# A change to a kernel

A Trainium2 kernel in raw Bass. Each change is traced through the code before it is run; then its result is given, and at the end why.

## The inputs

From the reference program:

~~~python
D_MODEL = 1024
BATCH = 1
SEQ = 256
DEPTH = 1
CHUNK = 64
Q_BLOCK = 128
N_MEM = 256
MIX_WIDTH = D_MODEL
FOX_WIDTH = MIX_WIDTH // 2
HGRN_WIDTH = MIX_WIDTH - FOX_WIDTH
FOX_HEAD_DIM = 64
FOX_HEADS = FOX_WIDTH // FOX_HEAD_DIM
HGRN_KEY_DIM = 128
HGRN_HEADS = HGRN_WIDTH // HGRN_KEY_DIM
HGRN_VAL_DIM = HGRN_WIDTH // HGRN_HEADS
X_HEADS = 4
X_HEAD_DIM = D_MODEL // X_HEADS
D_FF = 4 * D_MODEL
EPS = 1e-6
SPLITS = (FOX_WIDTH, FOX_WIDTH, FOX_WIDTH, FOX_HEADS, HGRN_WIDTH, HGRN_WIDTH, HGRN_WIDTH, HGRN_WIDTH)
IN_COLS = sum(SPLITS)
MEM_TOKENS = 256
N_MEM_HEADS = 4
DH_MEM = 128
MEM_WIDTH = N_MEM_HEADS * DH_MEM
N_DIFF_HEADS = 8
DH_DIFF = 64
DIFF_Q_WIDTH = N_DIFF_HEADS * 2 * DH_DIFF
DIFF_V_WIDTH = N_DIFF_HEADS * 2 * DH_DIFF
POOL_WINDOWS = (2, 4, 8, 16)
POOL_GROUPS = len(POOL_WINDOWS)
POOL_GROUP_WIDTH = 128
POOL_WIDTH = POOL_GROUPS * POOL_GROUP_WIDTH
N_BRANCHES = 3
D_FF_2 = 2816
CONV_WIDTH = 3
NORM_EPS = 1e-6
_drawn_inputs = setup_inputs
def setup_inputs(seed=0):
    out = dict(first_inputs(seed))
    for name, value in second_inputs(seed + 1).items():
        if name != "x":
            out[name + "_2"] = value
    return out
def setup_inputs(seed=0):
    import zlib
    import numpy as np
    out = dict(_drawn_inputs(seed))
    spreads = {}
    factors = {'norm_mix_g': 2.892,
     'hgrn_lb_logits': 8.0,
     'hgrn_norm_g': 5.323,
     'norm_x_g': 8.0,
     'norm_mem_g': 8.0,
     'lambda_q1_2': 64.0,
     'lambda_k1_2': 3.225,
     'lambda_q2_2': 22.04,
     'norm_mem_2': 8.0,
     'conv_b_2': 3.411,
     'norm_ff_g': 8.0,
     'lambda_k2_2': 8.0,
     'subln_g_2': 8.0,
     'pool_scale_2': 8.0}
    for name, (base, spread) in spreads.items():
        noise = np.random.default_rng([zlib.crc32(name.encode()), seed]).standard_normal(out[name].shape)
        drawn = base * np.exp(spread * noise) if base else spread * noise
        out[name] = __import__('jax').numpy.asarray(drawn.astype(out[name].dtype))
    for name, factor in factors.items():
        out[name] = (out[name] * factor).astype(out[name].dtype)
    return out
~~~

## The kernel

This version passes the check below. Parts that the changes do not touch are left out, as marked.

~~~python
from contextlib import ExitStack
import concourse.bass as bass
from concourse import mybir
F32 = mybir.dt.float32
F32R = mybir.dt.float32r
U32 = mybir.dt.uint32
BF16 = mybir.dt.bfloat16
ALU = mybir.AluOpType
ACT = mybir.ActivationFunctionType
AX = mybir.AxisListType.X
P = 128
D = 1024
KT = D // P
T = 256
TT = T // P
FOX = 512
# ... lines 17 to 29 left out
PAD = 16
def plan(w):
    slabs, first = [], {}
    def cols(name, wt, c0, n, nk=8, c=256, evac="act", k0=0):
        first[name] = len(slabs)
        for j in range(n):
            ap = wt[k0 * P:(k0 + nk) * P, c0 + j * c:c0 + (j + 1) * c].rearrange("(k p) c -> p k c", p=P)
            slabs.append(("T", ap, nk, c, evac))
    def half(name, wt, c0, n, evac="act"):
        first[name] = len(slabs)
# ... lines 40 to 44 left out
        first[name] = len(slabs)
# ... lines 46 to 53 left out
    cols("fk", wi, 512, 2)
    half("fv", wi, 1024, 1)
    half("gi", wi, 2568, 1)
    half("gg", wi, 3080, 1, evac="dve")
    cols("xk", w["w_xkv"], 0, 4)
    half("xv", w["w_xkv"], D, 2)
    cols("km", w["w_mem_kv_2"], 0, 2)
# ... lines 61 to 76 left out
    rows("w3", w["w_out_2"], 4)
# ... lines 78 to 83 left out
def two_blocks(nc, w, out):
    w = dict(w)
    for k in ("x", "mem", "mem_2", "w_in", "w_out", "w_xq", "w_xkv", "w_xo", "w1", "w2", "w_in_2", "w_attn_branch_2",
              "w_pool_branch_2", "w_mem_kv_2", "w_mem_branch_2", "w_out_2", "w_up_2", "w_down_2"):
        w[k] = w[k][0]
    slabs, first = plan(w)
    NS = len(slabs)
# ... lines 91 to 95 left out
    landed = [0] * NS
    for n in range(NS):
        landed[n] = (landed[n - RING] if n >= RING else 0) + (16 if n < first["cv"] else 32)
    with ExitStack() as ctx:
# ... lines 100 to 111 left out
        xn = sb("xn", [P, TT, D])
# ... lines 113 to 118 left out
        dg = sb("dg", [P, TT, P])
        ss = sb("ss", [P, 10, 2, 2])
        rs = sb("rs", [P, 10, 2])
# ... lines 122 to 127 left out
        with ExitStack() as st:
            xkT = sb("xkT", [P, KT, T], at=st)
            xv = sb("xv", [P, TT, D], at=st)
            with ExitStack() as r1:
# ... lines 132 to 134 left out
                gi = sb("gi", [P, TT, FOX], at=r1)
                gg = sb("gg", [P, TT, FOX], at=r1)
# ... lines 137 to 143 left out
                mhi = sb("mhi", [P, KT, T], F32R, at=r1)
                mlo = sb("mlo", [P, KT, T], F32R, at=r1)
# ... lines 146 to 178 left out
        with ExitStack() as r5:
            gpost = sb("gpost", [P, D], at=r5)
# ... lines 181 to 189 left out
        acc = ctx.enter_context(nc.psum_tensor("acc", [P, 2, TT, 512], F32))
        names = ["norm_mix_g", "norm_x_g", "norm_mem_g", "norm_ff_g", "norm_mix_pre_2", "norm_mem_2", "norm_ffn_pre_2"]
        C = {n: 8 * i + (8 if i else 0) for i, n in enumerate(names)}
        C["pool_scale_2"], C["lb"], C["hgrn_norm_g"], C["subln_g_2"], C["conv_b_2"] = 64, 8, 68, 69, 70
        C["conv_w_2"] = 114
# ... lines 195 to 201 left out
        pw_in, gfin_in, gpost_in, gpost2_in, stored = (sem(n) for n in "pw_in gfin_in gpost_in gpost2_in stored".split())
# ... lines 203 to 205 left out
        nrm = sems("nrm", "src ss rs dg")
        part_done = sem("part_done")
        fil = sems("fil", "t hi lo")
        hg = sems("hg", "sig f ln b sq qs d e z prod merged out sq2 ss rs rec rd gsig gg kk")
# ... lines 210 to 216 left out
        lamx, oss, ors, gx, gates_ready, h_ready, post_made = (
            sem(n) for n in "lamx oss ors gx gates_ready h_ready post_made".split())
        mix = sems("mix", "f hi lo")
        cvs = sems("cvs", "base tap1 y gelu f hi lo")
        FILL, g0 = {}, 0
        for name, n in (("x", 4), ("mem", 4), ("mem2", 4), ("rec", 2), ("h1", 4), ("h2", 4), ("x2", 4), ("a", 4), ("h4", 4)):
            FILL[name] = (g0, n)
            g0 += n
        NORM = {n: i for i, n in enumerate(["x", "mem", "mem2", "h1", "h2", "h3", "x2", "mix", "h4", "end"])}
        SRC = {n: 4 * i for i, n in enumerate(["h1", "h2", "h3", "x2", "h4", "end"])}
        SS = {n: 4 * i for i, n in enumerate(["x", "mem", "mem2", "h1", "h2", "h3", None, "mix", "h4", "end"])}
        RS = {n: 2 * i for i, n in enumerate(["x", "mem", "mem2", "h1", "h2", "h3", "mix", "h4", "end"])}
        DG = {n: 2 * i for i, n in enumerate(["x", "mem", "mem2", "h1", "h2", "x2", "h4"])}
        PARTS = {first[n] + k - 1: 3 * i for i, (n, k) in enumerate((("wo", 4), ("xo", 4), ("w2", 16), ("w3", 4), ("wd", NT2 // 2)))}
# ... lines 231 to 237 stand in the diff
            return SRC["h3"] + 2 * q + 1 + (name == "x2") if name in ("h3", "x2") else SRC[name] + q + 1
        def wait_quarter(engine, n, q):
            if q < 3:
                engine.wait_ge(part_done, PARTS[n] + q + 1)
            else:
                engine.wait_ge(slab_done, n + 1)
        LEVELS = 9
        def slab(t, n, nk):
            return t[:, n % RING, :nk * slabs[n][3]].rearrange("p (k c) -> p k c", k=nk)
        def fill_bank(name, g):
            b = BANKS[name][(g - FILL[name][0]) % len(BANKS[name])]
            return tb[:, b, :] if b < 4 else acc[:, (b - 4) // 2, b % 2, :]
# ... lines 250 to 253 left out
        def quarter(t, q):
            tt, c = QUARTERS[q]
            return t[:, tt, c * 512:c * 512 + 512]
# ... lines 257 to 263 left out
        def _(sp):
            def load(n, src=None, wait=None):
                if n >= RING:
                    sp.wait_ge(lo_ready, n - RING + 1 if wait is None else wait)
                _, ap, nk, c, _ = slabs[n]
                dst, src = slab(raw, n, nk), ap if src is None else src
                if n < first["cv"]:
                    sp.dma_start(dst, src).then_inc(raw_landed[n % RING], 16)
                    return
                for part in range(2):
                    if len(src.shape) == 4:
                        d, s = dst[:, :, part * P:part * P + P], src[:, :, part, :]
                    else:
                        d, s = dst[:, part, :], src[:, part, :]
# ... lines 278 to 287 left out
            for n in names[1:]:
                sp.dma_start(fs[C[n]:C[n] + 8, 0, 0:P], w[n].rearrange("a (k p) -> (a k) p", p=P)).then_inc(rows_in, 16)
# ... lines 290 to 312 left out
            for n in range(first["cv"] + 21, NS):
                load(n)
        @block.gpsimd
        def _(pool):
# ... lines 317 to 321 left out
            def select(t, pattern, base, chan, op, fill):
                link(pool.affine_select(out=t, in_=t, compare_op=op, fill=fill, base=base, pattern=pattern,
# ... lines 324 to 333 left out
            def rms(name):
                k = NORM[name]
                for t in range(TT):
                    pool.wait_ge(nrm["ss"], SS[name] + 2 * t + 2)
                    link(pool.tensor_scalar(rs[:, k, t:t + 1], ss[:, k, t, 0:1], ss[:, k, t, 1:2], EPS, ALU.add, ALU.add))
                    pool.tensor_tensor(rs[:, k, t:t + 1], rs[:, k, t:t + 1], half_neg[:, 0:1], ALU.pow).then_inc(nrm["rs"], 1)
            def rms_twice(name):
                k = NORM[name]
                for t in range(TT):
                    pool.wait_ge(nrm["ss"], SS[name] + 4 * t + 4)
                    m, both = rs[:, k, t:t + 1], rs[:, k + 1, t:t + 1]
                    pool.tensor_tensor(both, ss[:, k + 1, t, 0:1], ss[:, k + 1, t, 1:2], ALU.add)
                    link(pool.tensor_scalar(m, ss[:, k, t, 0:1], ss[:, k, t, 1:2], EPS, ALU.add, ALU.add))
                    link(pool.tensor_scalar(both, m, EPS, both, ALU.mult, ALU.add))
                    pool.tensor_tensor(rs[:, k:k + 2, t], rs[:, k:k + 2, t], half_neg[:, 0:2], ALU.pow).then_inc(nrm["rs"], 1)
# ... lines 349 to 357 left out
            pool.wait_ge(fil["t"], FILL["x"][0] + 4)
            pool.dma_start(xn[:, :, :], w["mem"].rearrange("(t p) c -> p t c", p=P)).then_inc(mem_in, 16)
            rms("mem")
            pool.wait_ge(fil["t"], FILL["mem"][0] + 4)
            pool.dma_start(xn[:, :, :], w["mem_2"].rearrange("(t p) c -> p t c", p=P)).then_inc(mem2_in, 16)
            rms("mem2")
# ... lines 364 to 371 left out
            pool.wait_ge(hg["ss"], 1)
            link(pool.tensor_scalar(small[:, 8:16], small[:, 0:8], 1.0 / P, EPS, ALU.mult, ALU.add))
            pool.tensor_tensor(small[:, 8:16], small[:, 8:16], half_neg[:, 0:8], ALU.pow).then_inc(hg["rs"], 1)
# ... lines 375 to 392 left out
            for g, win in enumerate(POOL_W):
                src, width, b = upad[:, g, :], 1, 0
                while width < win:
                    dst = uw[:, b, :]
                    link(pool.tensor_tensor(dst[:, PAD:], src[:, PAD:], src[:, PAD - width:PAD + T - width], ALU.add))
                    src, width, b = dst, 2 * width, 1 - b
                n = win - 1
                dst = uw[:, b, :]
                pool.tensor_scalar(dst[:, PAD + n:], src[:, PAD + n:], 1.0 / win, 0.0, ALU.mult, ALU.add)
                link(pool.tensor_tensor(dst[:, PAD:PAD + n], src[:, PAD:PAD + n], rcnt[:, 0:n], ALU.mult))
                link(pool.tensor_tensor(upad[:, g, PAD:], dst[:, PAD:], upad[:, g, PAD:], ALU.subtract))
            pool.sem_inc(pl["ready"], 1)
            pool.wait_ge(oss, 1)
            link(pool.tensor_scalar(small[:, 32:48], small[:, 16:32], 1.0 / P, EPS, ALU.mult, ALU.add))
            pool.tensor_tensor(small[:, 32:48], small[:, 32:48], half_neg[:, :], ALU.pow).then_inc(ors, 1)
            pool.wait_ge(df["scores"], 8)
            pool.dma_start(gpost[:, :], w["norm_mix_post_2"].broadcast_to([P, D])).then_inc(gpost_in, 16)
            rms("mix")
            rms("h4")
            pool.dma_start(gpost[:, :], w["norm_ffn_post_2"].broadcast_to([P, D])).then_inc(gpost2_in, 16)
            rms("end")
        @block.tensor
        def _(pe):
# ... lines 416 to 419 left out
            def split_ready(n, value=None):
                pe.wait_ge(hi_ready, n + 1 if value is None else value)
                pe.wait_ge(lo_ready, n + 1 if value is None else value)
# ... lines 423 to 427 left out
            def t_slab(n, hi, lo, bank, value=None, fresh=None):
# ... lines 429 to 431 left out
                for c in range(slabs[n][3] // P):
                    o = tb[:, bank + c // 2, (c % 2) * T:(c % 2) * T + T]
                    for k in range(nk):
                        if fresh and c == 0 and k % 2 == 0:
                            pe.wait_ge(fil["lo"], FILL[fresh][0] + k // 2 + 1)
# ... lines 437 to 439 left out
            def half_slab(n, hi, lo, k0, pair):
                split_ready(n)
                b_hi, b_lo = slab(whi, n, 4), slab(wlo, n, 4)
                for t in range(TT):
                    o = acc[:, pair, t, :]
                    for k in range(4):
                        a = (k0 + k, slice(t * P, t * P + P))
                        last = mm3(o, hi[:, a[0], a[1]], lo[:, a[0], a[1]], b_hi[:, k, :], b_lo[:, k, :],
                                   k0 + k == 0, k0 + k == 7)
                last.then_inc(slab_done, 1)
            def row_slab(n, hi, lo, k0, nk_all):
                split_ready(n)
                b_hi, b_lo = slab(whi, n, 2), slab(wlo, n, 2)
                for t in range(TT):
                    for c in range(2):
                        o = acc[:, c, t, :]
                        for k in range(2):
                            a = slice(t * P, t * P + P)
                            last = mm3(o, hi[:, k0 + k, a], lo[:, k0 + k, a], b_hi[:, k, c * 512:c * 512 + 512],
                                       b_lo[:, k, c * 512:c * 512 + 512], k0 + k == 0, k0 + k == nk_all - 1)
                        if n in PARTS and (t, c) != (1, 1):
                            last.then_inc(part_done, 1)
                last.then_inc(slab_done, 1)
            def fill_rows(name, src):
                g0, n = FILL[name]
                for g in range(g0, g0 + n):
                    if g - g0 >= len(BANKS[name]):
                        pe.wait_ge(fil["lo"], g - 1)
                    o = fill_bank(name, g)
                    for k in range(2):
                        for t in range(TT):
# ... lines 471 to 492 stand in the diff
                pe.wait_ge(fil["lo"], g0 + n)
            def keep_clock(n):
                for _ in range(n):
                    pe.transpose(tb[:, 3, 0:P], ident[:, :], ident[:, :])
            pe.wait_ge(consts_ready, 1)
            pe.wait_ge(first_rows_in, 32)
            pe.transpose(acc[:, 0, 0, 0:16], fs[0:16, 0, 0:P], ident[0:16, 0:16]).then_inc(cols_t, 1)
            for t in range(TT):
                pe.wait_ge(x_in[t], 16)
            fill_norm("x", h)
            A = first["gf"]
            for n in range(A, first["fv"]):
                if n >= 2:
                    emptied(n - 2)
                if n == 1:
                    pe.wait_ge(fil["lo"], 4)
                t_slab(n, xhi, xlo, n % 2, fresh=None if n else "x")
                if n == 1:
                    pe.wait_ge(rows_in, 16 * 12)
                    pe.transpose(acc[:, 0, 1, 0:NC0], fs[0:NC0, 0, 0:P], ident[0:NC0, 0:NC0])
                    for i in range(2):
                        last = pe.transpose(acc[:, 0, 1, NC0 + 66 * i:NC0 + 66 * i + 66], fs[0:66, 0, P * (i + 1):P * (i + 2)],
                                            ident[0:66, 0:66])
# ... lines 516 to 526 stand in the diff
            def fox_scores(i):
                if i == 0:
                    emptied(first["fk"] + 1)
                    pe.wait_ge(fx["F"], 1)
                    pe.wait_ge(fil["lo"], FILL["mem"][0] + 4)
                pe.wait_ge(fox["read"], i) if i else None
                p0, c = (i % 2) * 64, i // 2
                for o, s, t in ((tb[:, 2, 0:P], P, 0), (tb[:, 2, P:384], T, 1)):
                    pe.matmul(o, ident[:, i:i + 1].broadcast_to([P, P]), negF[:, 0:s], start=True, stop=False)
# ... lines 536 to 554 left out
            def hg_products(m):
                if m == 0:
                    pe.wait_ge(hg["kk"], 2)
                    pe.wait_ge(hg["qs"], 2)
                    emptied(first["gi"] + 1)
# ... lines 560 to 577 left out
            def hg_out():
                pe.wait_ge(hg["merged"], LEVELS)
                for i in range(HG_H):
                    v = slice(i * P, i * P + P)
                    pe.matmul(acc[:, 1, 0, v], am[:, i, :], gi[:, 0, v], start=True, stop=True)
                    pe.matmul(acc[:, 1, 1, v], am[:, 8 + i, :], gi[:, 0, v], start=True, stop=False)
                    last = pe.matmul(acc[:, 1, 1, v], am[:, 4 + i, :], gi[:, 1, v], start=False, stop=True)
                last.then_inc(hg["out"], 1)
            filled("mem")
            B = first["xk"]
            for i in range(12):
                n = B + i
                if i == 8:
# ... lines 591 to 593 left out
                    fill_norm("mem2", xn)
                elif i == 9:
                    filled("mem2")
                if n < first["xv"]:
                    emptied(n - 2 if i >= 2 else first["fk"] + i)
                    t_slab(n, mhi, mlo, n % 2)
                elif n < first["km"]:
                    if i == 4:
                        emptied(first["gg"] + 1)
                    elif i == 6:
                        emptied(first["xv"] + 1)
                    half_slab(n, mhi, mlo, 4 * (i % 2), 0)
                elif n < first["vm"]:
                    t_slab(n, mhi, mlo, n % 2, fresh="mem2" if i == 8 else None)
                else:
                    if i == 10:
                        emptied(first["xv"] + 3)
                    half_slab(n, mhi, mlo, 4 * (i % 2), 0)
# ... lines 612 to 618 left out
                elif i == 8:
# ... lines 620 to 622 left out
                elif i == 9:
                    hg_out()
                elif i == 11:
                    pe.wait_ge(hg["rec"], 1)
                    fill_rows("rec", dz[:, 1, :].rearrange("p (t c) -> p t c", t=TT))
# ... lines 628 to 630 left out
            for j in range(4):
                if j == 2:
                    filled("rec")
                row_slab(first["wo"] + j, xhi, xlo, 2 * j, 8)
            emptied(first["km"] + 1)
            fill_norm("h1", h)
# ... lines 637 to 662 left out
            for j in range(4):
# ... lines 664 to 672 left out
                elif j == 2:
# ... lines 674 to 689 left out
            fill_norm("h2", h)
# ... lines 691 to 708 left out
            pe.wait_ge(nrm["src"], SRC["x2"] + 4)
            fill_norm("x2", xn)
            for n in range(first["qd"], first["vd"]):
                if n >= first["qd"] + 2:
                    emptied(n - 2)
                elif n == first["qd"] + 1:
# ... lines 715 to 748 left out
            def mem_scores(i):
                if i:
                    pe.wait_ge(me["exp"], i)
                else:
                    emptied(first["qm"] + 1)
                for t in range(TT):
                    last = pe.matmul(acc[:, 1, 0, t * T:t * T + T], qmT[:, i, t * P:t * P + P], kmT[:, i, :], start=True, stop=True)
                last.then_inc(me["scores"], 1)
# ... lines 757 to 769 left out
                for mt in range(TT):
                    last = pe.matmul(acc[:, 0, 1, 0:T], vm[:, mt, i * P:i * P + P], mpt[:, mt * T:mt * T + T],
                                     start=mt == 0, stop=mt == 1)
                last.then_inc(me["pv"], 1)
            for i in range(16):
                n = first["up"] + i
                emptied(n - 2 if i >= 2 else first["kd"] + 2 + i)
                t_slab(n, xhi, xlo, n % 2)
                if 1 <= i <= 8:
# ... lines 779 to 787 stand in the diff
                if 10 <= i <= 13:
                    mem_values(i - 10)
                if 9 <= i <= 12:
                    mem_transpose(i - 9)
                if i == 14:
                    pe.wait_ge(me["pvlo"], 4)
                    pe.wait_ge(pw_in, 16)
                    pe.wait_ge(pl["ready"], 1)
                    for g in range(4):
# ... lines 797 to 806 left out
            fill_rows("a", xn)
# ... lines 808 to 817 left out
            for j in range(4):
                pe.wait_ge(mix["lo"], j + 1)
                row_slab(first["w3"] + j, yhi, ylo, 2 * j, 8)
            emptied(first["ab"] + 3)
            keep_clock(28)
            fill_norm("h4", h)
            t_loop("cv", 7, "h4")
# ... lines 825 to 827 left out
            pe.wait_ge(dve_emptied, dve_evacs[first["w3"] + 3])
# ... lines 829 to 832 left out
        def _(act):
# ... lines 834 to 838 left out
            def hi(n, value=None):
                if n >= NS:
                    return
                if value is None:
# ... lines 843 to 857 left out
            def sumsq(name, src, quarters=range(4), of=None, counted=None):
                k = NORM[name]
                for q in quarters:
                    if of is not None:
                        wait_quarter(act, of, q)
                    elif name in SRC:
                        act.wait_ge(nrm["src"], src_count(name, q))
                    count = SS[name] + q if counted is None else counted
                    if count:
                        act.wait_ge(nrm["ss"], count)
# ... lines 868 to 876 stand in the diff
                        kt = k0 + (g - g0) * 2 + k
                        c = gain if shared else gain + kt
                        last = act.activation(dst[:, kt, :], o[:, k * T:k * T + T], ACT.Copy, scale=cols[:, c:c + 1])
                    last.then_inc(fil["hi"], 1)
            act.dma_start(fs[0:8, 0, 0:P], w["norm_mix_g"].rearrange("a (k p) -> (a k) p", p=P)).then_inc(first_rows_in, 16)
            act.dma_start(fs[8:16, 0, 0:P], w["hgrn_lb_logits"].rearrange("a (k p) -> (a k) p", p=P)).then_inc(first_rows_in, 16)
            act.wait_ge(consts_ready, 1)
            act.activation(small[:, 63:64], half_neg[:, 0:1], ACT.Sigmoid)
            for t in range(TT):
# ... lines 886 to 889 left out
            fill("x", xhi, C["norm_mix_g"])
# ... lines 891 to 898 left out
            for j in range(2):
# ... lines 900 to 902 left out
                if j == 0:
                    act.wait_ge(mem_in, 16)
                    sumsq("mem", xn)
            act.wait_ge(hg["kk"], 2)
            act.activation(bb[:, :], dz[:, 0, :], ACT.Ln).then_inc(hg["ln"], 1)
            act.wait_ge(fx["z"], 1)
            link(act.activation(am[0:8, 2, :], am[0:8, 0, :], ACT.Exp, scale=-1.0))
            link(act.activation(am[0:8, 3, :], am[0:8, 1, :], ACT.Exp, scale=-1.0))
            act.activation(am[0:8, 2:4, :], am[0:8, 2:4, :], ACT.Ln, bias=1.0).then_inc(fx["l"], 1)
            hi(first["ff"] + RING)
# ... lines 913 to 919 stand in the diff
                hi(n + RING)
            for j in range(2):
# ... lines 922 to 930 stand in the diff
                n = first[name] + 1
                hi(n - 1 + RING)
                empty(n, dst[:, :, :], ACT.Copy, acc[:, j, :, :]).then_inc(act_emptied, 1)
                hi(n + RING)
            n = first["gg"] + 1
            hi(n - 1 + RING)
            empty(n, gg[:, :, :], ACT.Sigmoid, acc[:, 0, :, :]).then_inc(hg["gsig"], 1)
            hi(n + RING)
            def fox_exp(i):
# ... lines 940 to 961 left out
            for i in range(12):
                n = B + i
                if i == 8:
                    fill("mem2", mhi, C["norm_mem_2"])
                if n < first["xv"]:
                    empty(n, xkT[:, 2 * i:2 * i + 2, :], ACT.Copy, tbank(n)).then_inc(act_emptied, 1)
                elif n < first["km"]:
# ... lines 969 to 971 left out
                elif n < first["vm"]:
                    j = n - first["km"]
                    empty(n, kmT[:, 2 * j:2 * j + 2, :], ACT.Copy, tbank(n)).then_inc(act_emptied, 1)
                elif i == 11:
# ... lines 976 to 987 left out
                elif i == 8:
                    fox_hi(7)
                elif i == 9:
                    act.wait_ge(hg["out"], 1)
                    act.activation(dz[:, 1, :], acc[:, 1, :, :], ACT.Square).then_inc(hg["sq2"], 1)
                elif i == 11:
                    fill("rec", xhi, C["hgrn_norm_g"], k0=4, shared=True)
# ... lines 995 to 997 left out
            fill("h1", xhi, C["norm_x_g"])
# ... lines 999 to 1015 left out
            for j in range(4):
# ... lines 1017 to 1021 left out
                elif j == 2:
# ... lines 1023 to 1036 left out
            fill("h2", xhi, C["norm_ff_g"])
            for j in (2, 3):
                hi(first["xo"] + j + RING)
            def relu_step(bank, done, j, dst):
                act.wait_ge(slab_done, done)
                act.activation(ru[:, :], tb[:, bank, :], ACT.Relu).then_inc(act_emptied, 1)
            def relu_hi(dst, sq_count):
                act.wait_ge(ffn["sq"], sq_count)
                act.activation(dst, sq[:, :], ACT.Copy).then_inc(ffn["hi"], 1)
# ... lines 1046 to 1060 left out
            for q in range(4):
                sumsq("h3", h, [q], counted=SS["h3"] + 2 * q)
                sumsq("x2", xn, [q], counted=SS["h3"] + 2 * q + 1)
            fill("x2", xhi, C["norm_mix_pre_2"])
# ... lines 1065 to 1093 left out
            def diff_out(i):
                act.wait_ge(df["pv"], i + 1)
                for t in range(TT):
                    last = act.activation(xn[:, t, i * P:i * P + P], acc[:, 0, 1, t * P:t * P + P], ACT.Copy, scale=rden[:, 0, t:t + 1])
# ... lines 1098 to 1112 left out
            for i in range(16):
                n = first["up"] + i
                if i < 2:
                    dst = upad[:, 2 * i:2 * i + 2, PAD:]
                    empty(n, dst, ACT.Copy, tbank(n).rearrange("p (k t) -> p k t", k=2)).then_inc(act_emptied, 1)
                elif i < 4:
# ... lines 1119 to 1139 left out
                if i == 14:
                    act.wait_ge(pl["mm"], 1)
                    for g in range(4):
                        c = C["pool_scale_2"] + g
# ... lines 1144 to 1146 left out
            fill("a", xhi, C["subln_g_2"], shared=True)
# ... lines 1148 to 1150 left out
            def mix_hi(j):
                act.wait_ge(mix["f"], j + 1)
                act.activation(yhi[:, 2 * j:2 * j + 2, :], mixf[:, :], ACT.Copy).then_inc(mix["hi"], 1)
# ... lines 1154 to 1156 left out
            for j in range(2):
                hi(first["w3"] + j + RING)
            sumsq("mix", acc, of=first["w3"] + 3)
            sumsq("h4", h)
            fill("h4", xhi, C["norm_ffn_pre_2"])
            for j in (2, 3):
                hi(first["w3"] + j + RING)
            def conv_base(b, done, j):
                act.wait_ge(slab_done, done)
                for g in range(2):
                    a = C["conv_w_2"] + 2 * 44 + g * NT2
                    c = C["conv_b_2"] + g * NT2
# ... lines 1169 to 1191 left out
            sumsq("end", acc, of=NS - 1)
            for q, (t, c) in enumerate(QUARTERS):
                act.wait_ge(nrm["src"], SRC["end"] + q + 1)
                act.dma_start(out[0, t * P:t * P + P, c * 512:c * 512 + 512], quarter(h, q)).then_inc(stored, 16)
            act.wait_ge(stored, 64)
        @block.vector
        def _(dve):
# ... lines 1199 to 1203 left out
            def lo(n, value=None):
                if n >= NS:
                    return
                dve.wait_ge(hi_ready, n + 1 if value is None else value)
                m = slabs[n][2] * slabs[n][3]
                dve.tensor_tensor(wlo[:, n % RING, :m], raw[:, n % RING, :m], whi[:, n % RING, :m].bitcast(F32),
                                  ALU.subtract).then_inc(lo_ready, 1)
            def loop_lo(i, n):
                lo(n, i * RING + (n + 1))
            def diagonals(name, tiles=(0, 1)):
                k, by = NORM[name], "h3" if name == "x2" else name
                if DG[name] and tiles[0] == 0:
                    g0, n = FILL[[m for m in DG if DG[m] == DG[name] - 2][0]]
                    dve.wait_ge(fil["t"], g0 + n)
# ... lines 1218 to 1226 stand in the diff
                        kt = k0 + (g - g0) * 2 + k
                        c = gain if shared else gain + kt
                        last = dve.scalar_tensor_tensor(dst[:, kt, :], o[:, k * T:k * T + T], cols[:, c:c + 1],
                                                        dst_hi[:, kt, :].bitcast(F32), ALU.mult, ALU.subtract)
                    last.then_inc(fil["lo"], 1)
            def tbank(n):
                return tb[:, n % 2, :]
            def residual(n, name):
                for q in range(4):
                    if q == 3:
                        diagonals(name, (0,))
                    wait_quarter(dve, n, q)
                    t, c = QUARTERS[q]
                    dve.tensor_tensor(quarter(h, q), acc[:, c, t, :], quarter(h, q), ALU.add).then_inc(nrm["src"], 1)
                dve.wait_ge(nrm["src"], SRC[name] + 4)
# ... lines 1242 to 1245 left out
            diagonals("x")
            dve.wait_ge(cols_ready, 1)
            dve.tensor_tensor(small[:, 48:52], cols[:, C["lb"]:C["lb"] + 4], cols[:, C["lb"] + 4:C["lb"] + 8],
                              ALU.subtract).then_inc(lb_ready, 1)
            lo(0)
            fill("x", xhi, xlo, C["norm_mix_g"])
# ... lines 1252 to 1257 left out
            dve.tensor_reduce(den[:, 3, 0:2], fpt[:, 1, 0:128].rearrange("p (a c) -> p a c", a=2), AX, ALU.add)\
                .then_inc(lamx, 1)
            dve.wait_ge(lb_ready, 2)
            link(dve.tensor_scalar(small[:, 48:52], small[:, 52:56], -1.0, 1.0, ALU.mult, ALU.add))
            A = first["gf"]
            for j in range(2):
                dve.wait_ge(act_emptied, act_evacs[A + j])
                for i in range(2):
                    s = slice(j * 512 + i * T, j * 512 + i * T + T)
                    hd = 2 * j + i
                    last = dve.tensor_scalar(dz[:, 0, s], dz[:, 0, s], small[:, 48 + hd:49 + hd], small[:, 52 + hd:53 + hd],
                                             ALU.mult, ALU.add)
                link(last)
                s = slice(j * 512, j * 512 + 512)
                link(dve.tensor_scalar(kk[:, s], dz[:, 0, s], -1.0, 1.0, ALU.mult, ALU.add))
                dve.tensor_scalar(dz[:, 0, s], dz[:, 0, s], LN_MIN, None, ALU.max).then_inc(hg["kk"], 1)
                lo(A + j + RING)
            for j in range(2):
# ... lines 1276 to 1282 left out
                if j == 0:
                    diagonals("mem")
# ... lines 1285 to 1292 left out
            link(dve.tensor_scalar(zf, tb[0:8, n % 2, 0:T], small[0:8, 59:60], None, ALU.add))
# ... lines 1294 to 1299 left out
            for s in range(8):
                last = dve.tensor_tensor_scan(dz[:, 0, s * P:s * P + P], bb[:, s * P:s * P + P], dz[:, 1, 0:P], 0.0,
                                              ALU.add, ALU.add)
            link(last)
            link(dve.tensor_copy(bb[:, :], dz[:, 0, :]))
            lo(first["ff"] + RING)
            dve.wait_ge(fx["l"], 1)
            lf = am[0:8, 2:4, :].rearrange("p a c -> p (a c)")
            link(dve.tensor_tensor(zf, lf, mz, ALU.subtract))
            dve.tensor_tensor_scan(negF[0:8, :], zf, am[0:8, 8:10, :].rearrange("p a c -> p (a c)"), 0.0, ALU.add, ALU.add)\
                .then_inc(fx["F"], 1)
# ... lines 1311 to 1322 stand in the diff
                    dve.wait_ge(hg["prod"], m - 1)
                z, b = lvl_view(dz[:, m % 2, :], m), lvl_view(bb[:, :], m)
                half = 1 << (m - 1)
                if m == LEVELS - 1:
                    mid = b[:, :, 0, half - 1:half].broadcast_to([P, b.shape[1], half])
                    dve.tensor_tensor(z[:, :, 0, :], b[:, :, 0, :], mid, ALU.subtract).then_inc(hg["d"], 1)
                    return
                b3 = b.rearrange("p g r u -> p g (r u)")
                mid = b3[:, :, half - 1:half].broadcast_to([P, b.shape[1], 2 * half])
                dve.tensor_tensor(z.rearrange("p g r u -> p g (r u)"), b3, mid, ALU.subtract).then_inc(hg["d"], 1)
            hg_diff(1)
            n = first["gg"] + 1
            dve.wait_ge(hg["gsig"], 1)
            dve.tensor_tensor(gg[:, :, :], acc[:, 0, :, :], gg[:, :, :], ALU.mult).then_inc(hg["gg"], 1)
            dve.wait_ge(hg["gg"], 1)
# ... lines 1338 to 1343 left out
            def fox_mask(i):
# ... lines 1345 to 1350 left out
                dve.tensor_tensor(s, tb[:, 2, 0:384], causal[:, :], ALU.add).then_inc(fox["read"], 1)
# ... lines 1352 to 1364 left out
            def hg_merge(m):
# ... lines 1366 to 1372 left out
                for t in range(TT):
                    o = acc[:, 1, t, :].rearrange("p (h t) -> p h t", h=4)
                    dst = am[:, 4 * t:4 * t + 4, :]
                    if m == 0:
                        eye = ident[:, :].rearrange("p (a t) -> p a t", a=1).broadcast_to([P, 4, P])
                        last = dve.tensor_tensor(dst, o, eye, ALU.mult)
                    else:
# ... lines 1380 to 1382 left out
                        dst = dst.rearrange("p h (g r u) -> p h g r u", r=2, u=half)[:, :, :, 1, :]
                        last = dve.copy_predicated(dst, mask, acc[:, 1, t, 0:256].rearrange("p (h g u) -> p h g u", h=4, u=half))
                last.then_inc(hg["merged"], 1)
            B = first["xk"]
            for i in range(12):
                if i == 8:
                    fill("mem2", mhi, mlo, C["norm_mem_2"])
# ... lines 1390 to 1398 left out
                elif i == 8:
                    hg_merge(8)
                    fox_lo(7)
                elif i == 9:
                    dve.wait_ge(hg["sq2"], 1)
                    dve.tensor_reduce(small[:, 0:8], dz[:, 1, :].rearrange("p (g v) -> p g v", v=P), AX, ALU.add)\
                        .then_inc(hg["ss"], 1)
                    dve.wait_ge(hg["rs"], 1)
# ... lines 1407 to 1412 left out
                    dve.tensor_tensor(dz[:, 1, :], dz[:, 1, :], gg[:, :, :].rearrange("p t c -> p (t c)"), ALU.mult)\
                        .then_inc(hg["rec"], 1)
                elif i == 11:
                    fill("rec", xhi, xlo, C["hgrn_norm_g"], k0=4, shared=True)
# ... lines 1417 to 1419 left out
            diagonals("h1", (1,))
            fill("h1", xhi, xlo, C["norm_x_g"])
# ... lines 1422 to 1456 left out
            diagonals("h2", (1,))
            fill("h2", xhi, xlo, C["norm_ff_g"])
# ... lines 1459 to 1463 left out
            def square_lo(dst, src_hi, k):
                dve.wait_ge(ffn["hi"], k)
                dve.tensor_tensor(dst, sq[:, :], src_hi.bitcast(F32), ALU.subtract).then_inc(ffn["lo"], 1)
# ... lines 1467 to 1484 left out
            for q in range(4):
                if q == 3:
                    diagonals("x2", (0,))
                wait_quarter(dve, n0 + 15, q)
                t, c = QUARTERS[q]
                dve.tensor_tensor(quarter(h, q), acc[:, c, t, :], quarter(h, q), ALU.add).then_inc(nrm["src"], 1)
                dve.wait_ge(nrm["src"], SRC["h3"] + 2 * q + 1)
                dve.tensor_tensor(quarter(xn, q), quarter(h, q), gbc[:, c * 512:c * 512 + 512], ALU.mult).then_inc(nrm["src"], 1)
            dve.sem_inc(dve_emptied, 1)
            diagonals("x2", (1,))
            fill("x2", xhi, xlo, C["norm_mix_pre_2"])
            for j in (14, 15):
                lo(n0 + j + RING)
            for t in range(TT):
                last = dve.tensor_scalar(h[:, t, :], xn[:, t, :], rs[:, NORM["h3"], t:t + 1], None, ALU.mult)
# ... lines 1500 to 1502 left out
            def diff_mask(i):
                for c in range(2):
# ... lines 1505 to 1511 left out
                    dve.scalar_tensor_tensor(s, ndist[:, :], ALIBI[i], tb[:, 2 + c, 0:384], ALU.mult, ALU.add)\
# ... lines 1513 to 1515 left out
            def diff_combine(i):
# ... lines 1517 to 1524 left out
                dve.scalar_tensor_tensor(s0[:, 0:P], s1[:, 0:P], rden[:, 1, 0:1], s0[:, 0:P], ALU.mult, ALU.add)
                dve.scalar_tensor_tensor(s0[:, P:384], s1[:, P:384], rden[:, 1, 1:2], s0[:, P:384], ALU.mult, ALU.add)\
# ... lines 1527 to 1542 left out
            o16 = xn[:, :, :].rearrange("p t (h e) -> p t h e", h=8)
            for i in range(16):
# ... lines 1545 to 1558 left out
                if i == 9:
                    dve.wait_ge(df["o"], 8)
                    sqv = qdT[:, :, :].rearrange("p k t -> p (k t)")
                    link(dve.tensor_tensor(sqv, xn[:, :, :].rearrange("p t c -> p (t c)"),
                                           xn[:, :, :].rearrange("p t c -> p (t c)"), ALU.mult))
                    dve.tensor_reduce(small[:, 16:32], sqv.rearrange("p (g e) -> p g e", e=P), AX, ALU.add).then_inc(oss, 1)
# ... lines 1565 to 1570 left out
                if i == 14:
                    dve.wait_ge(pl["hi"], 1)
                    for g in range(4):
                        c = C["pool_scale_2"] + g
# ... lines 1575 to 1588 left out
            fill("a", xhi, xlo, C["subln_g_2"], shared=True)
            lo(first["pb"] + 1 + RING)
            for j in range(2):
                times_gate(first["mb"] + j, 2 * j, 16 + 4 * j, 1024)
                lo(first["mb"] + j + RING)
                a, b = slice((8 + 4 * j) * T, (12 + 4 * j) * T), slice((16 + 4 * j) * T, (20 + 4 * j) * T)
                link(dve.tensor_tensor(gt[:, a], gt[:, a], gt[:, b], ALU.add))
            for j in range(4):
                times_gate(first["ab"] + j, j % 2, 2 * j, 512)
                a, b = slice(2 * j * T, (2 * j + 2) * T), slice((8 + 2 * j) * T, (10 + 2 * j) * T)
                dve.tensor_tensor(mixf[:, :], gt[:, a], gt[:, b], ALU.add).then_inc(mix["f"], 1)
                lo(first["ab"] + j + RING)
                dve.wait_ge(mix["hi"], j + 1)
                dve.tensor_tensor(ylo[:, 2 * j:2 * j + 2, :], mixf[:, :].rearrange("p (k t) -> p k t", k=2),
# ... lines 1603 to 1629 stand in the diff
            n0 = first["cv"]
            def conv_taps(b, j, k):
                dve.wait_ge(cvs["base"], k)
                for g in range(2):
                    c = C["conv_w_2"] + 44 + g * NT2
                    last = dve.scalar_tensor_tensor(cy[:, b, g, 1:], tb[:, b, g * T:g * T + T - 1],
                                                    cols[:, bass.ds(j + c, 1)], cy[:, b, g, 1:], ALU.mult, ALU.add)
                last.then_inc(cvs["tap1"], 1)
                dve.wait_ge(cvs["tap1"], k)
                for g in range(2):
                    c = C["conv_w_2"] + g * NT2
                    last = dve.scalar_tensor_tensor(cy[:, b, g, 2:], tb[:, b, g * T:g * T + T - 2],
                                                    cols[:, bass.ds(j + c, 1)], cy[:, b, g, 2:], ALU.mult, ALU.add)
# ... lines 1643 to 1656 left out
            with dve.Fori(0, 7) as i:
                for u in range(RING):
                    conv_taps((u + 1) % RING, i * RING + (u + 1), i * RING + (u + 2))
                    conv_product(u, i * RING + (u + 1))
                    dve.wait_ge(cvs["y"], i * RING + (u + 2))
                    dve.sem_inc(dve_emptied, 1)
                    loop_lo(i, n0 + u + 1 + RING)
                    conv_lo(i * RING + u, i * RING + (u + 1))
            conv_product(0, 22)
# ... lines 1666 to 1672 stand in the diff
         "pool_w_2", "pool_scale_2", "w_pool_branch_2", "norm_mem_2", "w_mem_kv_2", "w_mem_branch_2", "w_out_2",
         "norm_mix_post_2", "norm_ffn_pre_2", "w_up_2", "conv_w_2", "conv_b_2", "w_down_2", "norm_ffn_post_2"]
def kernel(**inputs):
    import numpy as np
    import concourse.bacc as bacc
    from concourse import mybir as _mybir
    from concourse.bass_utils import run_bass_kernel_spmd
    nc = bacc.Bacc("TRN2", target_bir_lowering=False, num_devices=1)
    arrays, w = {}, {}
# ... lines 1682 to 1688 left out
~~~

## The check

Each version is built for the chip and then run in the instruction-level simulator with its race detector on. The run must end, and the outputs must be finite and agree with the reference within bounds. A version can fail by a data race, a semaphore race, a deadlock, NaN or inf, wrong values, a read of memory that it has not written, or a refusal by the build. The simulator fills memory that was never written with NaN and refuses most reads of bytes that still belong to an earlier tile. The race detector takes semaphore waits and drains, with what follows from them, as order. Queue order serves between TensorE's matmuls and transposes, except in the row-tile case below; on another engine it does not order a compute instruction's write after an earlier compute instruction's read, whatever the distance. It also counts as data races, when nothing orders them, two engines on one PSUM bank and 32-partition quadrant, reads included; two matmuls from different row tiles of one tiling mode into one bank and quadrant; and two Pool instructions in which different Q7 cores both read or both write the same 16 partitions, the cores being counted from each operand's start partition. A wait on an engine's compute instruction covers its earlier compute instructions. Most reads of SBUF or PSUM bytes last written under another tensor's name are refused, padding included.

## Change 1, to the kernel above

~~~diff
--- before.py
+++ after.py
@@ -231,7 +231,7 @@
         QUARTERS = [(t, c) for t in range(TT) for c in range(2)]
         def fill_banks(n):
             return [n % 2, 2, 3, 1 - n % 2]
-        BANKS = {"x": fill_banks(0), "mem": [2, 3], "mem2": [first["km"] % 2, 2, 1 - first["km"] % 2, 4], "rec": [2, 3],
+        BANKS = {"x": fill_banks(0), "mem": [2, 3, 6, 7], "mem2": [first["km"] % 2, 2, 1 - first["km"] % 2, 4], "rec": [2, 3],
                  "h1": fill_banks(first["xq"]), "h2": fill_banks(0), "x2": fill_banks(first["qd"]), "a": [4, 6, 5, 7],
                  "h4": fill_banks(0)}
         def src_count(name, q):
@@ -471,22 +471,19 @@
                             last = pe.transpose(o[:, k * T + t * P:k * T + t * P + P],
                                                 src[:, t, ((g - g0) * 2 + k) * P:((g - g0) * 2 + k + 1) * P], ident[:, :])
                     last.then_inc(fil["t"], 1)
-            def fill_norm(name, src, part=None):
+            def fill_norm(name, src):
                 g0, n = FILL[name]
-                nb = len(BANKS[name])
-                for g in range(g0, g0 + n, nb) if part is None else [g0 + part * nb]:
-                    if g:
-                        pe.wait_ge(fil["lo"], g)
-                    for t in range(TT):
-                        pe.wait_ge(nrm["dg"], DG[name] + t + 1)
-                        for b in range(nb):
-                            o = fill_bank(name, g + b)
-                            for k in range(2):
-                                f = (g + b - g0) * 2 + k
-                                last = pe.matmul(o[:, k * T + t * P:k * T + t * P + P], src[:, t, f * P:f * P + P], dg[:, t, :],
-                                                 start=True, stop=True)
-                            if t == 1:
-                                last.then_inc(fil["t"], 1)
+                if g0:
+                    pe.wait_ge(fil["lo"], g0)
+                for t in range(TT):
+                    pe.wait_ge(nrm["dg"], DG[name] + t + 1)
+                    for g in range(n):
+                        for k in range(2):
+                            f = 2 * g + k
+                            last = pe.matmul(fill_bank(name, g0 + g)[:, k * T + t * P:k * T + t * P + P], src[:, t, f * P:f * P + P],
+                                             dg[:, t, :], start=True, stop=True)
+                        if t == 1:
+                            last.then_inc(fil["t"], 1)
             def filled(name):
                 g0, n = FILL[name]
                 pe.wait_ge(fil["hi"], g0 + n)
@@ -516,11 +513,12 @@
                     last.then_inc(cols_t, 1)
                 if n == 4:
                     pe.wait_ge(mem_in, 16)
-                if n in (4, 6):
-                    fill_norm("mem", xn, part=(n - 4) // 2)
+                    fill_norm("mem", xn)
             pe.wait_ge(cols_ready, 2)
             for j, name in enumerate(("fv", "gi", "gg")):
-                if name == "gg":
+                if name == "gi":
+                    pe.wait_ge(fil["lo"], FILL["mem"][0] + 4)
+                elif name == "gg":
                     emptied(first["fv"] + 1)
                 for k in range(2):
                     half_slab(first[name] + k, xhi, xlo, 4 * k, j % 2)
@@ -779,9 +777,11 @@
                     diff_transpose(i - 1)
                 if i < 8:
                     diff_scores(i)
+                elif i == 8:
+                    mem_scores(0)
                 if 1 <= i <= 8:
                     diff_values(i - 1)
-                if 8 <= i <= 11:
+                if 9 <= i <= 11:
                     mem_scores(i - 8)
                 if i == 10:
                     pe.wait_ge(df["o"], 8)
@@ -868,9 +868,9 @@
                     t, c = QUARTERS[q]
                     s = acc[:, c, t, :] if of is not None else quarter(src, q)
                     act.activation(junk[:, :], s, ACT.Square, scale=D ** -0.5, accum_out=ss[:, k, t, c:c + 1]).then_inc(nrm["ss"], 1)
-            def fill(name, dst, gain, k0=0, shared=False, groups=None):
+            def fill(name, dst, gain, k0=0, shared=False):
                 g0, n = FILL[name]
-                for g in [g0 + i for i in groups or range(n)]:
+                for g in range(g0, g0 + n):
                     act.wait_ge(fil["t"], g + 1)
                     o = fill_bank(name, g)
                     for k in range(2):
@@ -913,7 +913,7 @@
             act.wait_ge(lamx, 1)
             act.activation(rden[:, 3, 0:2], den[:, 3, 0:2], ACT.Exp).then_inc(lam_ready, 1)
             act.wait_ge(cols_ready, 2)
-            fill("mem", mhi, C["norm_mem_g"], groups=(0, 1))
+            fill("mem", mhi, C["norm_mem_g"])
             for j in range(2):
                 n = first["fq"] + j
                 empty(n, fqT[:, 2 * j:2 * j + 2, :], ACT.Copy, tbank(n), scale=0.125).then_inc(act_emptied, 1)
@@ -922,9 +922,7 @@
                 n = first["fk"] + j
                 empty(n, fkT[:, 2 * j:2 * j + 2, :], ACT.Copy, tbank(n)).then_inc(act_emptied, 1)
                 hi(n + RING)
-                if j == 0:
-                    fill("mem", mhi, C["norm_mem_g"], groups=(2, 3))
-                else:
+                if j:
                     act.wait_ge(mem2_in, 16)
                     sumsq("mem2", xn)
             for j, (name, dst) in enumerate((("fv", fv), ("gi", gi))):
@@ -1218,9 +1216,9 @@
                 for t in tiles:
                     dve.wait_ge(nrm["rs"], RS[by] + t + 1)
                     dve.tensor_scalar(dg[:, t, :], ident[:, :], rs[:, k, t:t + 1], None, ALU.mult).then_inc(nrm["dg"], 1)
-            def fill(name, dst_hi, dst, gain, k0=0, shared=False, groups=None):
+            def fill(name, dst_hi, dst, gain, k0=0, shared=False):
                 g0, n = FILL[name]
-                for g in [g0 + i for i in groups or range(n)]:
+                for g in range(g0, g0 + n):
                     dve.wait_ge(fil["hi"], g + 1)
                     o = fill_bank(name, g)
                     for k in range(2):
@@ -1311,12 +1309,10 @@
             dve.wait_ge(lam_ready, 1)
             link(dve.tensor_tensor(small[:, 56:57], rden[:, 3, 1:2], rden[:, 3, 0:1], ALU.subtract))
             link(dve.tensor_scalar(small[:, 56:57], small[:, 56:57], -LAM_INIT, None, ALU.add))
-            fill("mem", mhi, mlo, C["norm_mem_g"], groups=(0, 1))
+            fill("mem", mhi, mlo, C["norm_mem_g"])
             for n in range(first["fq"], first["gg"] + 1):
                 lo(n + RING)
-                if n == first["fk"]:
-                    fill("mem", mhi, mlo, C["norm_mem_g"], groups=(2, 3))
-                elif n == first["gi"]:
+                if n == first["gi"]:
                     diagonals("mem2")
             def hg_diff(m):
                 if m >= 2:
@@ -1603,27 +1599,32 @@
                                   yhi[:, 2 * j:2 * j + 2, :].bitcast(F32), ALU.subtract).then_inc(mix["lo"], 1)
             for j in range(2):
                 lo(first["w3"] + j + RING)
-            def post_norm(name, to, gain_in):
-                k = NORM[name]
+            def post_norm(name, n, to, gain_in):
+                k, made = NORM[name], 4 if name == "end" else 0
+                def gained(q):
+                    wait_quarter(dve, n, q)
+                    t, c = QUARTERS[q]
+                    dve.tensor_tensor(quarter(xn, q), acc[:, c, t, :], gpost[:, c * 512:c * 512 + 512], ALU.mult)\
+                        .then_inc(post_made, 1)
+                def added(t):
+                    dve.wait_ge(nrm["rs"], RS[name] + t + 1)
+                    for q in (2 * t, 2 * t + 1):
+                        dve.wait_ge(post_made, made + q + 1)
+                        dve.scalar_tensor_tensor(quarter(h, q), quarter(xn, q), rs[:, k, t:t + 1], quarter(h, q), ALU.mult, ALU.add)\
+                            .then_inc(nrm["src"], 1)
                 dve.wait_ge(gain_in, 16)
-                for t in range(TT):
-                    dve.wait_ge(nrm["rs"], RS[name] + t + 1)
-                    for c in range(2):
-                        q = 2 * t + c
-                        dve.scalar_tensor_tensor(quarter(xn, q), acc[:, c, t, :], rs[:, k, t:t + 1], gpost[:, c * 512:c * 512 + 512],
-                                                 ALU.mult, ALU.mult).then_inc(post_made, 1)
-                    for c in range(2):
-                        q = 2 * t + c
-                        if q == 3 and to in DG:
-                            diagonals(to, (0,))
-                        dve.wait_ge(post_made, q + 1 + (4 if name == "end" else 0))
-                        dve.tensor_tensor(quarter(h, q), quarter(h, q), quarter(xn, q), ALU.add).then_inc(nrm["src"], 1)
-                dve.wait_ge(nrm["src"], SRC[to] + 4)
+                for q in range(3):
+                    gained(q)
+                added(0)
+                gained(3)
+                dve.wait_ge(post_made, made + 4)
                 dve.sem_inc(dve_emptied, 1)
+                added(1)
+                if to in DG:
+                    diagonals(to)
             dve.wait_ge(fil["t"], FILL["a"][0] + 4)
             dve.wait_ge(h_ready, 1)
-            post_norm("mix", "h4", gpost_in)
-            diagonals("h4", (1,))
+            post_norm("mix", first["w3"] + 3, "h4", gpost_in)
             fill("h4", xhi, xlo, C["norm_ffn_pre_2"])
             for j in (2, 3):
                 lo(first["w3"] + j + RING)
@@ -1666,7 +1667,7 @@
             conv_lo(21, 22)
             for j in range(NT2 // 2):
                 lo(first["wd"] + j + RING)
-            post_norm("end", "end", gpost2_in)
+            post_norm("end", NS - 1, "end", gpost2_in)
 NAMES = ["x", "mem", "norm_mix_g", "w_in", "fox_f_bias", "hgrn_lb_logits", "hgrn_norm_g", "w_out", "norm_x_g",
          "norm_mem_g", "w_xq", "w_xkv", "w_xo", "norm_ff_g", "w1", "w2", "final_norm_g", "mem_2", "norm_mix_pre_2",
          "w_in_2", "lambda_q1_2", "lambda_k1_2", "lambda_q2_2", "lambda_k2_2", "subln_g_2", "w_attn_branch_2",
~~~

### Trace

1. The diff, in order.
 - `BANKS["mem"]`: `[2, 3]` becomes `[2, 3, 6, 7]`, which adds `acc[:, 1, 0, :]` and `acc[:, 1, 1, :]`.
 - PE `fill_norm`: `part` and the stride by `nb` go; one `fil["lo"]` wait, then t, g, k loops.
 - PE slab loop: `fill_norm("mem", xn)` once at n = 4, not in halves at 4 and 6.
 - PE half slabs: a `fil["lo"]` wait before `gi`.
 - PE `up` loop: at i = 8 `mem_scores(0)` goes ahead of `diff_values(7)`.
 - ACT `fill`: `groups` removed; `fill("mem")` handles all four groups; the second call is gone; `sumsq("mem2")` stays at j = 1.
 - DVE `fill`: the same, second call removed.
 - DVE `post_norm`: new argument `n`; multiplies by `gpost` first, into `xn`, then applies `rs`; the diagonals and `dve_emptied` move. Semaphores touched: `part_done`, `slab_done`, `post_made`, `nrm`.

2. `fill_norm` for names other than mem. x, mem2, h1, h2, x2 and h4 have four banks and n = 4, so the old outer loop ran once with g = g0. The old body ran t, b, k and incremented `fil["t"]` at t = 1 per bank. The new body gives the same matmuls, waits and increments. For x, g0 = 0 and no wait is made, as before. Equivalent.

3. mem banks. `FILL["mem"] = (4, 4)`, so groups 4, 5, 6, 7 go to banks 2, 3, 6, 7. `fill_bank(6)` has b = 6: `acc[:, 1, 0, :]`; group 7 has `acc[:, 1, 1, :]`. The wait is `fil["lo"] >= 4`, so x's four groups, on banks 0, 2, 3, 1, are read out by ACT and DVE. Are banks 6 and 7 in use earlier? The printed startup transposes write `acc[:, 0, 0]` and `acc[:, 0, 1]`, banks 4 and 5. The next printed user is `half_slab` with pair j % 2 = 1, the name `gi`, and there the new line `pe.wait_ge(fil["lo"], FILL["mem"][0] + 4)` waits for 8. Each DVE lo pass follows the ACT hi pass of its group through `fil["hi"]`, so 8 covers both readers.

4. Could the merged fill deadlock? PE reaches it after `t_slab(4)`, needs `mem_in`, and `nrm["dg"]` at 3 and 4. `diagonals("mem")` comes in DVE's earlier loop, and ACT's `sumsq("mem", xn)` precedes `fill("mem")`. ACT then waits for `fil["t"]` 5 to 8, all of which PE issues before slab 5, and DVE waits for `fil["hi"]` 5 to 8. The waits on `fx["z"]` and `fx["l"]` rest on the `ff` slab, issued before or with n = 4. Nothing in PE's fill needs a later ACT or DVE step. The counts stay 5, 6, 7, 8, so Pool's wait for 8 before it overwrites `xn` with `mem_2` still covers every matmul. `diagonals("mem2")` also waits for `fil["t"] >= 8`. `fox_scores(0)` on bank 2 waits for `fil["lo"] >= 8`. This closes.

5. `mem_scores(0)` at i = 8. It writes bank 6, `acc[:, 1, 0, :]`, after `emptied(first["qm"] + 1)`. `diff_out` reads bank 5 and the diff scores sit in banks 2 and 3. Is bank 6 a target of `diff_transpose(7)`, whose reader `diff_values(7)` used to wait for? The lines of `diff_transpose` are left out, so this stays undecided. The call adds no wait that depends on `diff_values(7)`, so no cycle comes from PE's side. It still writes before `mem_scores(1)`, which waits on `me["exp"]`.

6. `post_norm` counters. `PARTS` gives w3 + 3 the base 9 and the last wd slab 12. `row_slab` runs (t, c) = (0,0), (0,1), (1,0), incrementing `part_done` each, then (1,1) with `slab_done`. For mix the waits are 10, 11, 12, then `slab_done` n + 1; for end 13, 14, 15. `QUARTERS` has the same order, so `gained(q)` never reads before the matmuls of its quarter have completed.
 `post_made` for mix counts 1 to 3, then 4 after `gained(3)`; `added(0)` waits for 1 and 2. With `made = 4` for end the waits are 5 to 8. They match.
 The algebra (acc · gpost) · rs + h equals (acc · rs) · gpost + h up to rounding.

7. Operands of the new instructions. `gained` has one PSUM input, `acc`, and one SBUF input, `gpost`. `added` has SBUF tensors and a `[P, 1]` scalar `rs`. All start at partition 0, so both are legal. `xn` as destination: the wait on `fil["t"]` for "a" is kept ahead of mix. Before end, `rms("h4")` and its chain from `nrm["src"]` lie between the mix reads of `xn` and the new writes.

8. What did the removed order protect? The old first access to `acc` followed `dve.wait_ge(nrm["rs"], RS[name] + t + 1)`. Pool raises `rs` after `nrm["ss"] >= SS[name] + 2 * t + 2`, that is, after ACT's two squares of that t. So every DVE read of `acc[:, c, t, :]` came after ACT's read of the same bank.
 Now `gained(q)` waits only on `wait_quarter(dve, n, q)`. Meanwhile ACT runs `sumsq("mix", acc, of=first["w3"] + 3)`: `wait_quarter(act, of, q)`, then `act.activation(junk, acc[:, c, t, :], ACT.Square, ...)`. Both engines are released by the same `part_done >= 10` for q = 0, and both read `acc[:, 0, 0, :]`, bank 4, on all 128 partitions.

9. Does another line order the pair? DVE's earlier waits in this stretch are `fil["t"]` for "a", `h_ready` and `gpost_in >= 16`; none follows ACT's mix squares, which cannot start before `part_done` 10. ACT's own wait there is on `nrm["ss"]`, which the squares themselves count up. ACT waits on nothing that `gained` raises: `post_made` has no printed ACT wait, and `nrm["src"]` is first awaited in `sumsq("h4", h)`, later. So neither access waits for the other in either direction. The first `nrm["rs"]` wait is in `added(0)`, after `gained(0)`, `gained(1)` and `gained(2)`; by then three banks have been read without order.
 The Trainium skill's PSUM page says that ScalarE and VectorE on one bank and quadrant at once raise `PSUM_COLLISION`, reads against reads included, and colliding readers mostly get wrong data. Both being reads does not save it.

10. Remaining checks. For q = 3 the pair is bank 7, again with only `slab_done` in common; `added(0)` has waited for rs of t = 0 only. The end call repeats the pattern with `sumsq("end", acc, of=NS - 1)`. `dve_emptied` now rises after `post_made >= made + 4`, so DVE's own reads are complete; ACT's fourth square is no longer implied by it. `fill_norm("h4")` waits on `nrm["dg"]`, which follows `rs` for h4 and so ACT's later squares. `diagonals("h4")` after `added(1)` gets its `rs` from `sumsq("h4")`, fed by all four `nrm["src"]` increments, so there is no cycle.

11. Weighing. The mem fill closes and the moved `mem_scores(0)` is undecided. The reordered `post_norm` leaves ACT's Square and DVE's multiply on the same PSUM bank and quadrants with no order, on every schedule, since no semaphore path links them. No hang or build refusal is visible before that. The forecast is a data race by PSUM bank conflict, first at the mix norm, quarter 0.

Verdict before the run: it fails with a data race (chance of passing: 4 in 100).

### Result

The version failed with a data race.

~~~text
PsumBankConflict: PSUM bank conflict (core 0): Activation READ(acc) and the earlier DVE READ(acc) both use PSUM bank 4, partitions 0-31, and nothing orders them: the earlier instruction is DVE instruction #550 and engine Activation is only synchronized with DVE instructions through #548.
Prior Instruction I-8025 : DVE TensorTensor wait:S[part_done]>=10 out=[dt.float32@xn_set:[[2048, 128], [1, 512]]] in=[dt.float32@acc_set:[[2048, 128], [1, 512]], dt.float32@gpost_set:[[1024, 128], [1, 512]]] op=AluOpType.mult  update:S[post_made]++1
Current Instruction I-6748 : ACT Activation wait:S[nrm_ss]>=28 out=[dt.bfloat16@junk_set:[[512, 128], [1, 512]], dt.float32@ss_set+28:[[40, 128], [1, 1]]] in=[dt.float32@acc_set:[[2048, 128], [1, 512]], 0, 0.03125, 0] func=ActivationFunctionType.Square  update:S[nrm_ss]++1
~~~

## Trying a fix

Step 8 found this fault: the message's bank 4 pair is `gained(0)`, waiting on `post_norm`'s `part_done` 10, and ACT's mix Square, waiting on `nrm["ss"]` 28. Each `gained(q)` must wait for that quarter's Square; inside `gained`, one wait also mends the end call.

~~~diff
--- before.py
+++ after.py
@@ -1603,4 +1603,5 @@
                 k, made = NORM[name], 4 if name == "end" else 0
                 def gained(q):
+                    dve.wait_ge(nrm["ss"], SS[name] + q + 1)
                     wait_quarter(dve, n, q)
                     t, c = QUARTERS[q]
~~~

The waits become 29 to 32 for mix and 37 to 40 for end, one per completed Square, so both engines' reads of each bank are ordered, and `dve_emptied` covers ACT again. ACT's squares need nothing from `gained`, and the old code already waited for them through `rs`, so no cycle is added. The message comes after the `up` loop, which speaks for the moved `mem_scores(0)`. A later fault around `xn` or `h` remains the main risk. Chance of passing: 90 in 100.

The patched version passed the check.

The message shows the missing order for quarter 0 of the mix call, and the printed waits leave the other quarters and the end call open in the same way. Either order of the two reads would satisfy the rule; the patch takes the Square first. Nothing else in the change fails the check; it was not run on a chip. The patch cures the fault in both calls. It gives up the overlap of a quarter's multiply with its own Square, and each `gained(q)` still precedes the `nrm["rs"]` wait of its own t. The kept `wait_quarter(dve, n, q)` is now redundant, since that Square waits for the same quarter. The printed code shows no further place to mend.

## Why change 1 failed

The deciding rule, in the check and in the Trainium skill's PSUM page, covers two engines on one bank and quadrant, reads included. Before the change, the `nrm["rs"]` wait stood ahead of every DVE read of `acc` in `post_norm`, and it followed both squares of that t. The page reports error 1004 and mostly wrong data when such reads collide, so a chip would be harmed whenever the two overlap in time.

The trace in hindsight. The forecast was right. Steps 8 and 9 decided it, and both hold: they found the removed wait and the shared release. Step 5 rested on the left-out lines of `diff_transpose`; the patched version keeps `mem_scores(0)` at i = 8 and passes, which settles that doubt for the simulator, as it does the mem fill on banks 6 and 7. Step 10 named the same race at q = 3 and in the end call, and the lost link from `dve_emptied` to ACT's fourth square. The patched version has none of these, since each `gained(q)` waits for `SS[name] + q + 1`, and so `gained(3)` for `SS[name] + 4`.

To carry over. When a change moves a PSUM read ahead of a semaphore wait, check which other engine's read of that bank the wait also ordered; a producer's semaphore that releases both readers does not by itself order them, and reads by two engines in one bank and quadrant still conflict.
